# A change to a kernel

A Trainium2 kernel in Tile. Each change is traced through the code before it is run; then its result is given, and at the end why.

## The inputs

From the reference program:

~~~python
D_MODEL = 2048
BATCH = 1
SEQ = 256
DEPTH = 2
GRID_W = 64
N_MIXERS = 2
HEAD_DIM = 128
A_HEADS = 16
A_KV_HEADS = 4
ROPE_THETA = 10000.0
A_Q_BLOCK = 128
A_QKV_WIDTH = (A_HEADS + 2 * A_KV_HEADS) * HEAD_DIM
B_GROUPS = ((128, 1), (512, 4), (2048, 16))
B_HEADS_PER_GROUP = 8
B_Q_BLOCK = 64
B_WIDTH = len(B_GROUPS) * B_HEADS_PER_GROUP * HEAD_DIM
B_QKV_WIDTH = 3 * B_WIDTH
REL_BUCKETS = 32
REL_MAX_DISTANCE = 1024
D_FF = 5632
CONV_WIDTH = 3
EPS = 1e-6
NEG_INF = -1e30
N_A_LAYERS = (DEPTH + 1) // 2
N_B_LAYERS = DEPTH // 2
kernel_name = "hybrid_axial_gqa_dilated_convffn_encoder"
_drawn_inputs = setup_inputs
def setup_inputs(seed: int = 0) -> dict:
    key = jax.random.key(seed)
    ks = jax.random.split(key, 16)
    f32 = jnp.float32
    nrm = lambda k, shape, sc: jax.random.normal(k, shape, f32) * sc
    return {
        "x": jax.random.normal(ks[0], (BATCH, SEQ, D_MODEL), f32),
        "a_w_qkv": nrm(ks[1], (N_A_LAYERS, D_MODEL, A_QKV_WIDTH), D_MODEL ** -0.5),
        "a_w_o": nrm(ks[2], (N_A_LAYERS, A_HEADS * HEAD_DIM, D_MODEL), (A_HEADS * HEAD_DIM) ** -0.5),
        "a_q_gain": 1.0 + nrm(ks[3], (N_A_LAYERS, HEAD_DIM), 0.02),
        "a_k_gain": 1.0 + nrm(ks[4], (N_A_LAYERS, HEAD_DIM), 0.02),
        "b_w_qkv": nrm(ks[5], (N_B_LAYERS, D_MODEL, B_QKV_WIDTH), D_MODEL ** -0.5),
        "b_w_o": nrm(ks[6], (N_B_LAYERS, B_WIDTH, D_MODEL), B_WIDTH ** -0.5),
        "rel_bias": nrm(ks[7], (REL_BUCKETS, len(B_GROUPS) * B_HEADS_PER_GROUP), 0.5),
        "mix_norm": 1.0 + nrm(ks[8], (DEPTH, D_MODEL), 0.02),
        "ffn_norm": 1.0 + nrm(ks[9], (DEPTH, D_MODEL), 0.02),
        "w_up": nrm(ks[10], (DEPTH, D_MODEL, 2 * D_FF), D_MODEL ** -0.5),
        "conv_w": nrm(ks[11], (DEPTH, CONV_WIDTH, 2 * D_FF), CONV_WIDTH ** -0.5),
        "conv_b": nrm(ks[12], (DEPTH, 2 * D_FF), 0.01),
        "w_down": nrm(ks[13], (DEPTH, D_FF, D_MODEL), D_FF ** -0.5),
        "final_norm": 1.0 + nrm(ks[14], (D_MODEL,), 0.02),
    }
def setup_inputs(seed=0):
    import zlib
    import numpy as np
    out = dict(_drawn_inputs(seed))
    spreads = {}
    factors = {'a_q_gain': 8.0,
     'a_k_gain': 8.0,
     'mix_norm': 8.0,
     'conv_b': 5.507,
     'final_norm': 21.625,
     'ffn_norm': 4.929,
     'rel_bias': 3.565}
    for name, (base, spread) in spreads.items():
        noise = np.random.default_rng([zlib.crc32(name.encode()), seed]).standard_normal(out[name].shape)
        drawn = base * np.exp(spread * noise) if base else spread * noise
        out[name] = __import__('jax').numpy.asarray(drawn.astype(out[name].dtype))
    for name, factor in factors.items():
        out[name] = (out[name] * factor).astype(out[name].dtype)
    return out
~~~

## The kernel

This version passes the check below. Parts that the changes do not touch are left out, as marked.

~~~python
from contextlib import ExitStack
import concourse.bass as bass
import concourse.tile as tile
from concourse import mybir
from concourse._compat import with_exitstack
F32 = mybir.dt.float32
F32R = mybir.dt.float32r
AF = mybir.ActivationFunctionType
ALU = mybir.AluOpType
AX = mybir.AxisListType
P = 128
D = 2048
NT = 256
NKT = D // P
EPS = 1e-6
NPAIR = 11
NROW = 32 * NPAIR
HALVES = ((0, 6), (6, 11))
# ... lines 19 to 24 stand in the diff
@with_exitstack
def tile_encoder(ctx: ExitStack, tc: tile.TileContext, x, xT, w_a, w_ao, q_gain, k_gain, w_b, w_bo,
                 rel_bias, gains, w_up, conv, w_down, final_norm, rope, ident_c, onehot, out):
    nc = tc.nc
    PS = bass.MemoryType.PSUM
    cpool = ctx.enter_context(tc.tile_pool(name="cpool", bufs=1))
    hpool = ctx.enter_context(tc.tile_pool(name="hpool", bufs=1))
    spool = ctx.enter_context(tc.tile_pool(name="spool", bufs=1))
    small = ctx.enter_context(tc.tile_pool(name="small", bufs=2))
    accp = ctx.enter_context(tc.tile_pool(name="accp", bufs=4, space=PS))
    psp = ctx.enter_context(tc.tile_pool(name="psp", bufs=4, space=PS))
    dpool = ctx.enter_context(tc.tile_pool(name="dpool", bufs=1, space=bass.MemoryType.DRAM))
    ident = cpool.tile([P, P], F32, name="ident")
    gain = cpool.tile([P, 4, NKT], F32, name="gain")
    nhalf = cpool.tile([P, 8], F32, name="nhalf")
    act0 = cpool.tile([P, 8], F32, name="act0")
    nc.gpsimd.memset(nhalf, -0.5)
    nc.scalar.dma_start(gain, gains)
# ... lines 43 to 49 stand in the diff
        return f"{s}_{uid[0]}"
    def ps_tile():
        return psp.tile([P, 512], F32, tag="ps", name=nm("ps"))
    turn = [0]
    def copy(o, i):
        turn[0] ^= 1
        if turn[0]:
            nc.scalar.activation(o, i, AF.Copy)
        else:
            nc.vector.tensor_copy(o, i)
    pending, spare, beside = [], [], []
    def start(gen):
        if next(gen, StopIteration) is not StopIteration:
            pending.append(gen)
    def step(mid=False):
# ... lines 65 to 67 left out
        while pending:
            if next(pending[0], StopIteration) is not StopIteration:
                return
            pending.pop(0)
        if spare and next(spare[0], StopIteration) is StopIteration:
            spare.pop(0)
# ... lines 74 to 79 left out
    def raw_tile():
        count[0] += 1
        if extra[0] and count[0] % 3 == 0:
            pool, tags = extra[0]
            tags.append(tags.pop(0))
# ... lines 85 to 88 left out
    def feed(accs, lhs, kg, wap, first, last, by_m=False, pieces=1, mid=None, begun=()):
        raws, w = [], 2048 // pieces
        for i in range(max(pieces, 2)):
            if pieces < 4 or i % 2 == 0:
                raws.append(raw_tile())
# ... lines 94 to 99 left out
        def mms(order):
            for m, kt in order:
                (wh, wl), j = hls[kt // 2], kt % 2
                xh, xl = lhs[4 * kg + kt][:2]
                st, sp = first and kt == 0 and m not in begun, last and kt == 3
                xh, xl = of_m(xh, m), of_m(xl, m)
                nc.tensor.matmul(accs[m], xh, wh[:, j, :], start=st, stop=False)
# ... lines 107 to 109 left out
        for s in range(2):
# ... lines 111 to 113 left out
            with tc.high_priority(offset=AHEAD):
                for i in range(max(pieces // 2, 1)):
                    c = slice(i, i + 1) if pieces == 4 else slice(0, 2)
                    nc.scalar.activation(wh[:, c], r[:, c], AF.Copy)
                    nc.vector.tensor_tensor(wl[:, c], r[:, c], wh[:, c].bitcast(F32), ALU.subtract)
            hls.append((wh, wl))
            if not by_m:
                for kt in (2 * s, 2 * s + 1):
                    mms([(m, kt) for m in range(2)])
                    step(kt % 2 == 0)
        if by_m:
            mms([(m, kt) for m in range(2) for kt in range(4)])
    def new_acc():
        return [accp.tile([P, 512], F32, tag="acc", name=nm("acc")) for _ in range(2)]
    def project(w, n, lhs, kgs, by_m=False):
        accs = new_acc()
        for i, kg in enumerate(kgs):
            end = i == len(kgs) - 1
            feed(accs, lhs, kg, w[n, kg], i == 0, end, by_m and end)
        return accs
    def fast_unit(acc, pick, wap0, wap1, begun, end, spot):
# ... lines 135 to 139 left out
        t1, t2, t4 = (spot(i) for i in range(3))
        sums = {3: (t1, b11, b12), 5: (b12, b12, b22), 7: (t2, t1, b22), 6: (t4, t2, b21)}
        for i, (q, r) in enumerate(((1, b11), (2, b21), (3, b22), (5, t1), (7, b12), (6, t2), (4, t4))):
# ... lines 143 to 150 left out
            for j in range(2):
                st = q not in begun and j == 0
# ... lines 153 to 176 left out
    def pair(wd, ns, lhs, order, spot, folds, post, hurry=0, ready=None):
        (a2, a4), (a3, a8) = new_acc(), new_acc()
        acc, begun = {2: a2, 3: a3, 4: a4, 8: a8}, set()
        sides = [a2, a4], [a3, a8]
        fasts = [kg for kg, side in order if side is None]
        added = []
        def finish(side):
            add_residual(sides[side], ns[side])
            added.append(side)
        def closing():
            yield from fold(acc, *ns, *folds())
            for side in range(2 if post else 0):
                yield
                while side not in added:
                    yield
                post(ns[side])
        for i, (kg, side) in enumerate(order):
            while ready is not None and kg not in ready:
                step()
            if side is None:
                if kg == fasts[0]:
                    while beside:
                        step(True)
                    while ready is not None and "u" not in ready:
                        step()
                    acc.update({q: ps_tile() for q in (1, 5, 6, 7)})
                later = {s for _, s in order[i + 1:]}
                end = [q for q, s in ((1, None), (5, None), (6, None), (7, None), (2, 0), (4, 0), (3, 1))
                       if not later & {None, s}]
                fast_unit(acc, lhs[-1 - kg], wd[ns[0], kg], wd[ns[1], kg], begun, end, spot)
                if kg == fasts[-1]:
                    beside.append(closing())
                    if 0 not in later:
                        finish(0)
                continue
            mine = ((2, 4), (3, 8))[side]
            end = not any(s in (side, None) for _, s in order[i + 1:])
            feed(sides[side], lhs, kg, wd[ns[side], kg], not begun.issuperset(mine), end,
                 begun=[m for m in range(2) if mine[m] in begun])
            begun.update(mine)
            for _ in range(hurry):
                if pending:
                    step()
            if end:
                finish(side)
# ... lines 222 to 273 left out
    def split_in_order(hi, lo, src):
        tc.keep_in_program_order(nc.scalar.activation(hi, src, AF.Copy))
        tc.keep_in_program_order(nc.vector.tensor_tensor(lo, src, hi.bitcast(F32), ALU.subtract))
# ... lines 277 to 283 left out
        nc.scalar.activation(hi, src, AF.Copy, scale=sc)
# ... lines 285 to 288 left out
        (lh, ll), (rh, rl) = lhsT, rhs
# ... lines 290 to 295 left out
    def pair_tile(pool, shape, tag, bufs=1, whole=False):
# ... lines 297 to 302 left out
    def pair_slot(kt, shape, dt=F32, name="pr"):
        return hpool.tile(shape, dt, tag=f"a{kt // 2}", name=nm(name))
    def new_slots(kts):
        slots = {}
        for kt in kts[::2]:
# ... lines 308 to 315 left out
    def quad_tile(pool, tag, bufs=1):
        return pool.tile([P, 4, 8, 32], F32, tag=tag, name=nm("quad"), bufs=bufs)
    def wide_tile(pool, tag, bufs=1):
        return pool.tile([P, 8, P], F32, tag=tag, name=nm("wide"), bufs=bufs)
    def quad_T(quad, at, src):
        nc.vector.transpose(quad[:, :, at, :], src.rearrange("p (x c t) -> p c x t", c=4, t=32))
    def quad_move(o, quad, qcs=QC):
# ... lines 323 to 330 left out
    def quad_place(o, quad, i0, i1):
        for i in range(i0, i1):
            q, c = QC[i]
            dst, src = o[32 * c:32 * c + 32, :, 32 * q:32 * q + 32], quad[32 * q:32 * q + 32, c]
# ... lines 335 to 338 left out
    def late_transpose(hT, n, g, pool, tag, new_quad):
# ... lines 340 to 343 left out
        if n < 3:
            quad = new_quad()
            for m in range(2):
                quad_T(quad, slice(m, 8, 2), h[:, m, n * 512:(n + 1) * 512])
# ... lines 348 to 356 left out
        space, quad_tag, wide_tag = next_space[0]
        src = h[:, :, n * 512:(n + 1) * 512]
        quad, o = quad_tile(space, *quad_tag), wide_tile(space, *wide_tag)
        for m in range(2):
            quad_T(quad, slice(m, 8, 2), src[:, m])
        quad_move(o, quad, BY_POOL)
        yield
        for q, c in BY_ACT:
            nc.scalar.activation(o[32 * c:32 * c + 32, :, 32 * q:32 * q + 32], quad[32 * q:32 * q + 32, c], AF.Copy)
        for q, c in BY_DVE:
            rows, cols = slice(32 * q, 32 * q + 32), slice(32 * c, 32 * c + 32)
            nc.vector.transpose(o[cols, :, rows].rearrange("p (j m) t -> p j m t", m=2),
                                src[rows].rearrange("p m (j c) -> p j m c", c=P)[:, :, :, cols])
# ... lines 370 to 375 left out
    def rsqrt_mean(dst, ss, n, eps=EPS):
        w = ss.shape[-1]
        ms = small.tile([P, w], F32, tag="ms", name=nm("ms"))
        nc.vector.tensor_scalar(ms, ss, 1.0 / n, eps, op0=ALU.mult, op1=ALU.add)
# ... lines 380 to 383 left out
    for _ in range(NWARM):
        nc.tensor.matmul(wps, warm[:, 0, :P], warm[:, 0, :], start=True, stop=True)
    def finish_rstd(ss):
        tot = small.tile([P, 2], F32, tag="tot", name=nm("tot"))
        nc.vector.tensor_reduce(tot, ss, axis=AX.X, op=ALU.add)
        rstd = small.tile([P, 2], F32, tag="rstd", name=nm("rstd"))
        rsqrt_mean(rstd, tot, D)
        return rstd
    def add_residual(accs, n):
        for m in range(2):
            hs = h[:, m, n * 512:(n + 1) * 512]
            nc.vector.tensor_tensor(hs, accs[m], hs, ALU.add)
    def new_ss():
        return small.tile([P, 2, 4], F32, tag="ss", name=nm("ss"))
    def junk_of(pool):
        return lambda: pool.tile([P, 512], F32, tag="junk", name=nm("junk"))
    def load_taps(l):
# ... lines 401 to 405 left out
        def turn():
# ... lines 407 to 412 left out
        return cw, turn()
    def evac_scaled(pool, accs, rstd, bufs=2):
        o = pool.tile([P, 2, 512], F32, tag="stg", name=nm("stg"), bufs=bufs)
        for m in range(2):
            nc.scalar.activation(o[:, m, :], accs[m], AF.Copy, scale=rstd[:, m:m + 1])
        return o
    def ffn(l, hT, ss_in, cw, g_next, last, side=None):
        with tc.tile_pool(name=nm("fpool"), bufs=1) as fp:
            junk = junk_of(fp)
            next_space[0] = fp, ("quad", 2), ("cv", 1)
            quad_tile(fp, "quad", 2)
            wide_tile(fp, "cv")
            fp.tile([P, 6, 2, P], F32R, tag="sx", name=nm("sx"), bufs=2)
# ... lines 426 to 428 left out
            part = small.tile([P, 2], F32, tag="part", name=nm("part"), bufs=1)
            hTn, ss = {}, new_ss()
            fins = []
            def fin(c0, c1):
                return fins[c0 // 512][:, c0 % 512:(c1 - 1) % 512 + 1]
            def load_fin():
                for n in range(4):
                    fins.append(hpool.tile([P, 512], F32, tag=f"x{n}", name=nm("fin")))
                    nc.gpsimd.dma_start(fins[n], final_norm[n * 512:(n + 1) * 512].partition_broadcast(P))
            def tap(n, j, i):
# ... lines 439 to 495 stand in the diff
                turned(s, blk[1], blk[0] - NPAIR in (HALVES[0][1] - 1, NPAIR - 1))
# ... lines 497 to 508 stand in the diff
                    if hf == 1:
                        plain_too(k0, 20 + 2 * fast.index(k0 // 4), *parts)
                    ready.add(k0 // 4)
                    yield
# ... lines 513 to 549 stand in the diff
                yield from act_split(value)
            def next_u():
                us.append(us.pop(0))
                return us[0]
            kgs = list(range(4))
            ready = set()
            for hf, (p0, p1) in enumerate(HALVES):
                slots = {}
                ready.clear()
                new_us()
                fast = (1, 2)
                last_value = None
# ... lines 562 to 570 stand in the diff
                        va = project2(w_up[l], 0, NPAIR, hT, kgs, 1, gate_done)
                    else:
                        gate_done(project(w_up[l], p, hT, kgs))
                        va = project(w_up[l], NPAIR + p, hT, kgs)
                    start(value_gen(va, value, gate, last_value))
                    last_value = value
                    if p == 1 and side is not None:
                        spare.append(side())
                start(flush(last_value))
                def post(n):
                    if hf == 1 and last:
                        for m in range(2):
                            hs = h[:, m, n * 512:(n + 1) * 512]
                            nc.scalar.activation(junk(), hs, AF.Square, accum_out=ss[:, m, n:n + 1])
                            nc.gpsimd.tensor_tensor(hs, hs, fin(n * 512, (n + 1) * 512), ALU.mult)
                        if n == 2:
                            nc.vector.tensor_reduce(part, ss[:, :, :3], axis=AX.X, op=ALU.add)
                            nc.vector.tensor_scalar(part, part, 1.0 / D, EPS, op0=ALU.mult, op1=ALU.add)
                    elif hf == 1:
                        sumsq_cols(ss, n, junk)
                        start(late_transpose(hTn, n, g_next, fp, "cg", lambda: quad_tile(fp, "quad", 2)))
                def done(accs, n):
                    add_residual(accs, n)
                    post(n)
                def square_into(hs, sc):
                    nc.vector.scalar_tensor_tensor(junk()[:, :hs.shape[-1]], hs, 1.0, hs, ALU.mult, ALU.mult,
                                                   accum_out=sc)
                def root(sc, base):
                    ms = small.tile([P, 1], F32, tag="ms", name=nm("ms"))
                    nc.vector.tensor_scalar(ms, sc, 1.0 / D, base, op0=ALU.mult, op1=ALU.add)
                    r = small.tile([P, 1], F32, tag="rstd", name=nm("rstd"))
# ... lines 602 to 604 left out
                def put(m, c0, c1, how, r):
                    hs = h[:, m, c0:c1]
                    if how == "fin":
                        nc.vector.scalar_tensor_tensor(hs, hs, r, fin(c0, c1), ALU.mult, ALU.mult)
                    elif how == "act":
                        nc.scalar.activation(hs, hs, AF.Copy, scale=r)
                    else:
                        nc.vector.tensor_scalar(hs, hs, r, None, op0=ALU.mult)
                def send(m, c0, c1, eng):
                    eng.dma_start(outv[m, :, c0:c1], h[:, m, c0:c1])
                def first_out(acc):
                    hs = h[:, 0, 1536:]
                    nc.vector.tensor_tensor(hs, acc, hs, ALU.add)
# ... lines 618 to 624 left out
                def last_out(acc, parts):
                    hs = h[:, 1, 1536:]
                    nc.vector.tensor_tensor(hs, acc, hs, ALU.add)
                    s2 = small.tile([P, 2], F32, tag="s2", name=nm("s2"), bufs=1)
                    ha, hb = hs[:, :NT], hs[:, NT:]
                    nc.vector.tensor_tensor(ha, parts[0], ha, ALU.add)
                    square_into(ha, s2[:, 0:1])
                    base = small.tile([P, 1], F32, tag="base", name=nm("base"), bufs=1)
                    nc.vector.tensor_scalar(base, s2[:, 0:1], 1.0 / D, part[:, 1:2], op0=ALU.mult, op1=ALU.add)
                    nc.gpsimd.tensor_tensor(ha, ha, fin(1536, 1536 + NT), ALU.mult)
                    nc.vector.tensor_tensor(hb, parts[1], hb, ALU.add)
# ... lines 636 to 641 left out
                    put(1, 1024, 1536 + NT, "dve", r)
                    send(1, 1024, 1536, nc.sync)
                    put(1, 1536 + NT, 2048, "fin", r)
                    send(1, 1536, 2048, nc.sync)
                np_ = p1 - p0
                wd = w_down[l][:, p0:p1]
                extra[0] = fp, ["raw2"]
                if last and hf == 1:
                    load_fin()
                rest = [kg for kg in range(np_) if kg not in fast]
                both = {kg: [(kg, 0), (kg, 1)] for kg in rest}
                f0, f1 = ([(kg, None)] for kg in fast)
                if hf == 0:
                    for ns in (0, 1), (2, 3):
                        pair(wd, ns, slots, both[0] + both[3] + [(4, 0)] + f0 + [(4, 1), (5, 0)] + f1 + [(5, 1)], spot, folds,
                             None, 3 * (ns[0] == 0), ready)
                    continue
                accs = new_acc()
                for kg in range(np_):
                    while kg not in ready:
                        step()
                    feed(accs, slots, kg, wd[0, kg], kg == 0, kg == np_ - 1)
                    for _ in range(3):
# ... lines 665 to 671 stand in the diff
                    project_last(wd, 3, slots, list(range(np_)), first_out, last_out)
                else:
                    done(project(wd, 3, slots, list(range(np_))), 3)
            assert not spare
            extra[0] = None
        return hTn, ss
    def out_proj(w, slots, kgs, late, g_next, junk, pool, tag, new_quad, cuts=(), units=None):
        hTn, ss = {}, new_ss()
        def post(n):
            sumsq_cols(ss, n, junk)
            start(late_transpose(hTn, n, g_next, pool, tag, new_quad))
        def done(accs, n):
            add_residual(accs, n)
            post(n)
        if units:
            fast, own, tmp, spot, folds, raws = units
            done(project2(w, 0, 1, slots, kgs, late, lambda a: done(a, 0), None, cuts,
                          [lambda kg=kg: recombined(kg, slots, own, tmp) for kg in fast]), 1)
            extra[0] = raws
            both = {kg: [(kg, 0), (kg, 1)] for kg in sorted(kgs) if kg not in fast}
            (k0, k1, k2, k3), (f0, f1) = both, fast
            pair(w, (2, 3), slots, both[k0] + both[k1] + [(f0, None)] + both[k2] + [(f1, None)] + both[k3],
                 spot, folds, post)
# ... lines 695 to 697 left out
        done(project2(w, 0, 1, slots, kgs, late, lambda a: done(a, 0), None, cuts), 1)
        for n in (2, 3):
            done(project(w, n, slots, kgs), n)
        return hTn, ss
    def recombined(kg, slots, own, tmp):
        (hi0, lo0), (hi1, lo1) = ([slots["t", kt][:, o::2, :] for o in range(2)] for kt in (4 * kg, 4 * kg + 2))
        r, st = tmp(), tmp()
        for b, (hi, lo) in enumerate(((hi0, lo0), (hi1, lo1))):
            yield
            nc.vector.tensor_tensor(r[:, 2 * b:2 * b + 2], hi.bitcast(F32), lo.bitcast(F32), ALU.add)
        v = r.rearrange("p (b j) (m t) -> p b j m t", b=2, m=2)
        s = st.rearrange("p i (j t) -> p i j t", j=2)
        a11, a21, a12, a22 = v[:, 0, :, 0], v[:, 0, :, 1], v[:, 1, :, 0], v[:, 1, :, 1]
        for o, x, y in ((0, a21, a22), (2, a21, a11), (1, a11, s[:, 0]), (3, a12, s[:, 1])):
            if o in (0, 1):
                yield
            nc.vector.tensor_tensor(s[:, o], x, y, ALU.subtract)
        yield
        hi, lo = own(kg)
        split_in_order(hi, lo, st)
        hi, lo = (t.rearrange("p i (j t) -> p i j t", j=2) for t in (hi, lo))
        pick = {1: (hi0[:, :, :P], lo0[:, :, :P]), 2: (hi1[:, :, :P], lo1[:, :, :P]), 4: (hi1[:, :, P:], lo1[:, :, P:])}
        for q, i in ((5, 0), (6, 1), (7, 2), (3, 3)):
            pick[q] = hi[:, i], lo[:, i]
        slots[-1 - kg] = pick
    def evac_split(pool, accs, rstd, whole=None):
        hi, lo = pair_tile(pool, [P, 2, 512], "v") if whole is None else (whole, None)
        for m in range(2):
            split_scaled(hi[:, m, :], lo if lo is None else lo[:, m, :], accs[m], rstd[:, m:m + 1])
        return hi, lo
    def heads_T(o, s):
        for hp in range(2):
# ... lines 730 to 732 left out
            for j in range(2):
                for m in range(2):
                    i = 2 * hp + j
                    nc.tensor.transpose(t[:, j * NT + m * P:j * NT + (m + 1) * P],
                                        s[:, m, i * P:(i + 1) * P], ident)
            hi, lo = (v[:, 2 * hp:2 * hp + 2, :].rearrange("p a c -> p (a c)") for v in o)
            with tc.high_priority(offset=AHEAD):
                split(hi, lo, t)
    def heads_T_dve(o, s, pool, tag):
        hi, lo = o
        t = hi if lo is None else pool.tile([P, 4, NT], F32, tag=tag, name=nm("tT"))
# ... lines 744 to 748 left out
        if lo is not None:
            split(hi, lo, t)
    def mixer_a():
        with tc.tile_pool(name="apool", bufs=1) as ap:
# ... lines 753 to 759 left out
            def tables():
                nc.sync.dma_start(rp, rope)
                for i, (nme, g) in enumerate((("k", k_gain), ("q", q_gain))):
# ... lines 763 to 765 left out
                    st = ap.tile([P, 2, P], F32, name="st_" + nme)
# ... lines 767 to 774 left out
            def load_xT(n):
# ... lines 776 to 778 left out
                def prep(j):
                    kt = 4 * n + j
# ... lines 781 to 811 left out
            def qk_post(accs, which, keep, scale=1.0, spread=False):
                s = evac_scaled(ap, accs, rstd[0], 1)
                ct, st = tabs[which]
# ... lines 815 to 819 left out
                for m in range(2):
                    if not spread:
                        nc.scalar.activation(sq[:, m, :], accs[m], AF.Square, scale=rstd[0][:, m:m + 1])
                    else:
                        for a in range(4):
                            nc.scalar.activation(junk()[:, :P], accs[m][:, a * P:(a + 1) * P], AF.Square,
                                                 scale=rstd[0][:, m:m + 1], accum_out=ssq[:, 4 * m + a:4 * m + a + 1])
# ... lines 827 to 842 left out
            slots = {}
# ... lines 844 to 857 left out
            cw, turn = load_taps(0)
# ... lines 859 to 867 left out
            def weigh(g, ro, rq, rqv, qT):
# ... lines 869 to 871 left out
                for i in range(4):
# ... lines 873 to 880 left out
                    nc.vector.tensor_tensor(mx, mx, rqv[:, :, i], ALU.mult)
                    if i % 2 == 0:
                        both = pair_slot(4 * g + i, [P, 4, NT])
                    pr = both[:, i % 2 * 2:i % 2 * 2 + 2]
                    l = small.tile([P, 2], F32, tag="l", name=nm("l"), bufs=3)
                    for m in range(2):
                        nc.scalar.activation(pr[:, m, :], s[:, m * NT:(m + 1) * NT], AF.Exp,
                                             bias=mx[:, m:m + 1], scale=rq[:, 4 * m + i:4 * m + i + 1],
                                             accum_out=l[:, m:m + 1])
                    nc.vector.reciprocal(l, l)
                    if (g, i) in ((3, 2), (3, 3)):
                        for m in range(2):
                            nc.scalar.activation(pr[:, m, :], pr[:, m, :], AF.Copy, scale=l[:, m:m + 1])
                    else:
                        nc.gpsimd.tensor_tensor(pr, pr, l[:, :, None].to_broadcast([P, 2, NT]), ALU.mult)
                    prs.append(pr)
                    if i % 2:
# ... lines 898 to 900 left out
                        beside.append(gen)
            def times_v(g, i, pTs):
# ... lines 903 to 906 left out
                slots.update(new_slots((at, at + 1)))
                for j, pT in enumerate((first, second)):
                    yield
                    ot = ps_tile()[:, :NT]
                    o = ot.rearrange("p (m c) -> p m c", m=2)
                    pT = tuple(t.rearrange("p (m k) c -> p k m c", m=2) for t in pT)
                    for kt in range(2):
                        mm3(o, v, pT, (slice(None), kt, slice(g * P, (g + 1) * P)), (slice(None), kt), kt == 0, kt == 1)
                    split(*slots[at + j], ot)
            def new_pT():
                return pair_tile(ap, [P, 4, P], "pT", 4)
            def turn_pair(i, prs):
                quad = pair_slot(16 + i, [P, 4, 8, 32], name="quad")
                for j in range(2):
                    yield
                    quad_T(quad, slice(4 * j, 4 * j + 4), prs[j].rearrange("p m c -> p (m c)"))
                return quad
            def by_transfer(g, i, prs):
                quad = yield from turn_pair(i, prs)
                there = dpool.tile([P, 4, 256], F32, tag="there", name=nm("there"), bufs=3)
                nc.gpsimd.dma_start(there, quad.rearrange("p c x t -> p c (x t)"))
# ... lines 928 to 931 left out
                o = pair_slot(20 + i, [P, 4, 8, 32], name="wide")
                for c in range(4):
                    nc.sync.dma_start(o[32 * c:32 * c + 32].rearrange("a q x t -> a q (x t)"),
                                      bass.AP(tensor=there.tensor, offset=there.offset + 256 * c,
                                              ap=[[1024, 32], [32768, 4], [1, 256]]))
                for _ in range(4 if g < 2 else 3):
                    yield
                def pTs():
                    for j in range(2):
                        pT = new_pT()
                        split_in_order(*(t.rearrange("p x (q t) -> p q x t", q=4) for t in pT),
                                       o[:, :, 4 * j:4 * j + 4, :])
                        yield pT
                yield from times_v(g, i, pTs())
            def by_copies(g, i, prs):
                quad = yield from turn_pair(i, prs)
                o = pair_slot(20 + i, [P, 8, P], name="wide")
                quad_move(o, quad)
                for _ in range(3):
                    yield
                def pTs():
                    for j in range(2):
                        pT = new_pT()
                        split_in_order(*pT, o[:, 4 * j:4 * j + 4])
                        yield pT
                yield from times_v(g, i, pTs())
            def by_identity(g, i, prs):
                def pTs():
                    for j in range(2):
                        t = ps_tile().rearrange("p (x c) -> p x c", c=P)
                        for m in range(2):
                            for kt in range(2):
                                nc.tensor.transpose(t[:, 2 * m + kt, :], prs[j][:, m, kt * P:(kt + 1) * P], ident)
                        pT = new_pT()
                        split(*pT, t)
                        yield pT
                yield
                yield
                yield from times_v(g, i, pTs())
            for g in range(4):
                start(attend(g, project(w_a, g, hT, kgs)))
            return *out_proj(w_ao, slots, kgs, 1, 1, junk, ap, "t2",
                             lambda: pair_slot(16, [P, 4, 8, 32], name="quad"), (2,)), cw
    scr = dpool.tile([24, 1024], F32, name="scr")
# ... lines 976 to 987 stand in the diff
            for _ in range(2):
                yield
            t = ps_tile()
            for part in (rh, rl):
                nc.tensor.matmul(t[:24, :], part, oh[:, c * 512:(c + 1) * 512], start=part is rh, stop=part is rl)
            nc.vector.tensor_copy(ln[:24, (1 - c) * 512:(2 - c) * 512][:, ::-1], t[:24, :])
        yield
        nc.gpsimd.dma_start(scr, ln[:24, :])
    def mixer_b(hT, ss_in):
        with tc.tile_pool(name="bpool", bufs=1) as bp:
# ... lines 998 to 1002 left out
            slots = {}
            kgs = list(range(4))
            btg = bp.tile([P, 2, 4, P], F32, tag="btg", name="btg")
            def lines(first, start, n=4):
                return bass.AP(tensor=scr.tensor, offset=scr.offset + first * 1024 + start - (P - 1),
                               ap=[[1, P], [1024, n], [1, P]])
            def biases(hf, g):
                if g == 0:
                    bt0 = [bp.tile([P, 2, 2, NT], F32, tag=f"e{n}", name=nm("bt0")) for n in range(2)]
                    for n in range(2):
                        for m in range(2):
                            for b in range(2):
                                rho, sig = divmod(255 + b - m, 2)
                                nc.gpsimd.dma_start(bt0[n][:, :, m, b * P:(b + 1) * P],
                                                    lines(4 * hf + 2 * n, 1023 - sig * 256 - rho, 2))
                    return [bt0[i // 2][:, i % 2].rearrange("p m (b c) -> p m b c", b=2)[:, :, :, ::-1]
                            for i in range(4)]
                bt = btg[:, g - 1]
                nc.gpsimd.dma_start(bt, lines(8 * g + 4 * hf, 1023 - 256 * (g + 1) - 127))
                return [bt[:, None, i, ::-1].to_broadcast([P, 2, P]) for i in range(4)]
# ... lines 1023 to 1033 stand in the diff
                    yield
                    yield from heads_T_dve(kT, ks, bp, "vl")
                def s_gen(g, accs, kT, bts, nmx=nmx, lsum=lsum, nmv=nmv, probs=probs, e=e):
                    qs = evac_scaled(bp, accs, rstd)
                    qT = pair_tile(bp, [P, 4, NT], "qT", 1, g > 0)
                    yield
                    yield
                    yield from heads_T_dve(qT, qs, bp, "vl")
                    W = NT if g == 0 else P
                    for i in range(4):
                        yield
                        s = ps_tile()
                        for m in range(2):
                            ks_ = (allp, i) if g == 0 else (allp, i, slice(m * P, (m + 1) * P))
                            mm3(s[:, m * W:(m + 1) * W], qT, kT, (allp, i, slice(m * P, (m + 1) * P)), ks_,
                                True, True)
                        lg = bp.tile([P, 2, NT], F32, tag="lg", name=nm("lg"), bufs=2)
# ... lines 1051 to 1054 left out
                        nc.vector.scalar_tensor_tensor(lgb, sv, SCALE, bts[i], ALU.mult, ALU.add)
                        nc.vector.tensor_reduce(nmv[:, g, :, i], lgv, axis=AX.X, op=ALU.max, negate=True)
                        sl = (2 * g + 1) * 4 + i
                        if i % 2 == 0:
                            both = pair_slot(sl, [P, 4, NT])
                        if g == 0:
                            pr = [both[:, i % 2 * 2 + m] for m in range(2)]
                        else:
                            pt = both[:, i % 2 * 2]
                            pr = [pt[:, :P], pt[:, P:], pt]
                        for m in range(2):
                            c = 4 * m + i
                            nc.scalar.activation(pr[m], lg[:, m, :W], AF.Exp, bias=nmx[:, g, c:c + 1],
                                                 accum_out=lsum[:, g, c:c + 1])
                        probs.append(pr)
                    if g < 2:
                        return
                    mn = small.tile([P, 8], F32, tag="mn", name=nm("mn"))
                    nc.vector.tensor_tensor(mn, nmx[:, 0, :], nmx[:, 1, :], ALU.min)
                    nc.vector.tensor_tensor(mn, mn, nmx[:, 2, :], ALU.min)
                    nc.vector.tensor_tensor(e, mn[:, None, :].to_broadcast([P, 3, 8]), nmx, ALU.subtract)
                    nc.scalar.activation(e, e, AF.Exp)
                    nc.vector.tensor_tensor(lsum, lsum, e, ALU.mult)
                    nc.vector.tensor_tensor(mn, lsum[:, 0, :], lsum[:, 1, :], ALU.add)
                    nc.vector.tensor_tensor(mn, mn, lsum[:, 2, :], ALU.add)
                    nc.vector.reciprocal(mn, mn)
                    nc.vector.tensor_tensor(e, e, mn[:, None, :].to_broadcast([P, 3, 8]), ALU.mult)
                vs = {}
                def value_stage(hf=hf, probs=probs, e=e, vs=vs):
                    turned, pTs, outs = {}, {}, {}
                    def turn_heads(quad, n, heads, first):
                        for i in heads:
                            if n < 2:
                                pr, at = probs[i], 4 * (i - first)
                                for m in range(2):
                                    nc.vector.tensor_scalar(pr[m], pr[m], e[:, 0, 4 * m + i:4 * m + i + 1], None,
                                                            op0=ALU.mult)
                                    quad_T(quad, slice(at + m, at + 4, 2), pr[m])
                            else:
# ... lines 1094 to 1096 left out
                                tc.keep_in_program_order(nc.vector.tensor_tensor(prv, prv, by_head, ALU.mult))
                                quad_T(quad, slice(2 * i, 2 * i + 2), pr)
                    def place(quad, n):
# ... lines 1100 to 1104 left out
                        if n < 2:
                            for i in range(2):
                                turned[0, 2 * n + i] = o[:, 4 * i:4 * i + 4].rearrange("p x c -> p (x c)")
                        else:
                            for i in range(4):
                                turned[n - 1, i] = o[:, 2 * i:2 * i + 2].rearrange("p x c -> p (x c)")
                    def new_quad():
                        return quad_tile(bp, "stg", 2)
                    def round_head(i):
                        both = bp.tile([P, 2, 2 * NT], F32R, tag="pT", name=nm("pT"), bufs=2)
                        pTs[i] = hi, lo = both[:, 0], both[:, 1]
                        src = turned.pop((0, i))
                        tc.keep_in_program_order(nc.scalar.activation(hi, src, AF.Copy))
                        nc.vector.tensor_tensor(lo, src, hi.bitcast(F32), ALU.subtract)
                    def times_v(g, heads):
                        for i in heads:
                            if i % 2 == 0:
                                outs[g] = ps_tile()
                            o = outs[g][:, i % 2 * NT:(i % 2 + 1) * NT]
                            pT = pTs.pop(i) if g == 0 else turned.pop((g, i))
                            for kt in range(2):
                                sel = (allp, kt, slice(i * P, (i + 1) * P))
                                if g == 0:
                                    mm3(o, vs[g], pT, sel, (allp, slice(kt * NT, (kt + 1) * NT)), kt == 0, kt == 1)
# ... lines 1129 to 1183 left out
            def spot(i):
                t = ("vh", 1) if i == 0 else ("pT", 2)
                return bp.tile([P, 2, 512], F32, tag=t[0], name=nm("sum"), bufs=t[1])
            def folds():
# ... lines 1188 to 1223 left out
    return rope, np.eye(P, dtype=np.float32), oh
# ... lines 1225 to 1227 left out
def kernel(**inputs):
# ... lines 1229 to 1238 left out
    ins = [
# ... lines 1240 to 1259 left out
    for name, v in ins:
        v = np.ascontiguousarray(v)
        arrays[f"in_{name}_dram"] = v
        args.append(nc.dram_tensor(f"in_{name}_dram", v.shape, mybir.dt.from_np(v.dtype), kind="ExternalInput").ap())
    args.append(nc.dram_tensor("out_0_dram", (NT, D), F32, kind="ExternalOutput").ap())
# ... lines 1265 to 1268 left out
~~~

## The check

Each version is built for the chip and then run in the instruction-level simulator with its race detector on. The run must end, and the outputs must be finite and agree with the reference within bounds. A version can fail by a data race, a semaphore race, a deadlock, NaN or inf, wrong values, a read of memory that it has not written, or a refusal by the build. The simulator fills memory that was never written with NaN and refuses most reads of bytes that still belong to an earlier tile. Tile gives a tile its slot at its first write; tiles of one tag take their slots in the order in which the code first writes them, while other ready work may be reordered; a deadlock over slots is found when the kernel is built.

## Change 1, to the kernel above

~~~diff
--- before.py
+++ after.py
@@ -19,6 +19,7 @@
 SCALE = 128.0 ** -0.5
 NRAW, NHL = 4, 4
 AHEAD = 60
+SPACE = 24
 NWARM = 11
 QC = [(q, c) for q in range(4) for c in range(4)]
 BY_POOL, BY_ACT, BY_DVE = QC[:7], QC[7:13], QC[13:]
@@ -43,7 +44,7 @@
     nc.scalar.activation(act0, nhalf, AF.Copy)
     nc.gpsimd.dma_start(ident, ident_c)
     h = hpool.tile([P, 2, D], F32, name="h")
-    small.tile([P, 8], F32, name="space", bufs=1)
+    small.tile([P, SPACE], F32, name="space", bufs=1)
     uid = [0]
     def nm(s):
         uid[0] += 1
@@ -439,57 +440,67 @@
                 k = 16 * n + 4 * (0, 2, 1, 3)[i] + j
                 return cw[:, k:k + 1]
             def u_tile(i):
-                return fp.tile([P, 4 * 2 * 129], F32, tag=f"u{i}", name=nm("u"))
+                return fp.tile([P, 4 * 264], F32, tag=f"u{i}", name=nm("u"))
             us = []
             def spot(i):
                 return u_tile(i)[:, :1024].rearrange("p (a c) -> p a c", a=2)
             def folds():
                 return [fp.tile([P, 2, 512], F32, tag=t, name=nm("fold")) for t in ("stg", "st")]
             def new_us():
-                us[:] = [u_tile(i).rearrange("p (j m t) -> p j m t", j=4, m=2) for i in range(3)]
-                for u in us:
-                    nc.gpsimd.memset(u[:, :, 0, P:], 0.0)
-            def halves(v):
-                return v.rearrange("p (m t) -> p m t", m=2)
+                us[:] = [u_tile(i).rearrange("p (q j t) -> p q j t", q=4, j=4) for i in range(3)]
+            def by_m(c, j):
+                return c[:, :, j].rearrange("p q (m t) -> p q m t", m=2)[:, :, :, :32]
+            def whole(c):
+                return c.rearrange("p q j (m t) -> p (q j m) t", m=2)[:, :, :32]
             def conv(blk):
                 n, u, c = blk
                 for j in range(4):
-                    tc.keep_in_program_order(nc.scalar.activation(
-                        halves(c[:, j]), u[:, j, :, :P], AF.Identity, bias=tap(n, j, 3), scale=tap(n, j, 1)))
+                    plain = u[:, :, j, 1:65].rearrange("p q (m t) -> p q m t", m=2)[:, :, ::-1]
+                    tc.keep_in_program_order(nc.scalar.activation(by_m(c, j), plain, AF.Identity, bias=tap(n, j, 3),
+                                                                  scale=tap(n, j, 1)))
                     if j == 1:
                         yield
-                flat = u.rearrange("p j m t -> p j (m t)")
                 for j in range(4):
-                    cj = halves(c[:, j])
+                    cj = c[:, :, j, :65]
                     for i, o in ((0, 0), (2, 1)):
-                        nc.vector.scalar_tensor_tensor(cj, halves(flat[:, j, o:o + NT])[:, ::-1], tap(n, j, i), cj,
-                                                       ALU.mult, ALU.add)
+                        nc.vector.scalar_tensor_tensor(cj, u[:, :, j, o:o + 65], tap(n, j, i), cj, ALU.mult, ALU.add)
                     if j == 1:
                         yield
             def turned(s, u, by_act=False):
-                quad = quad_tile(fp, "quad", 2)
+                quad = fp.tile([P, 4, 4, 66], F32, tag="quad", name=nm("quad"), bufs=2)
+                nc.gpsimd.memset(quad[:, :, :, ::65], 0.0)
                 for m in range(2):
-                    quad_T(quad, slice(m, 8, 2), s[:, m])
-                for i, (q, c) in enumerate(QC):
-                    o = u[32 * c:32 * c + 32, :, :, 32 * q:32 * q + 32]
-                    src = quad[32 * q:32 * q + 32, c].rearrange("p (j m) t -> p j m t", m=2)
-                    if i % 2 == 0 or not by_act:
-                        nc.gpsimd.tensor_copy(o, src)
-                    else:
-                        nc.scalar.activation(o, src, AF.Copy)
+                    nc.vector.transpose(quad[:, :, :, 33 - 32 * m:65 - 32 * m],
+                                        s[:, m].rearrange("p (j c t) -> p c j t", c=4, t=32))
+                if by_act:
+                    for i, (q, c) in enumerate(QC):
+                        o, src = u[32 * c:32 * c + 32, q], quad[32 * q:32 * q + 32, c]
+                        if i % 2 == 0:
+                            nc.gpsimd.tensor_copy(o, src)
+                        else:
+                            nc.scalar.activation(o, src, AF.Copy)
+                else:
+                    there = dpool.tile([P, 4, 264], F32, tag="turn", name=nm("turn"), bufs=3)
+                    nc.gpsimd.dma_start(there, quad.rearrange("p c j t -> p c (j t)"))
+                    for c in range(4):
+                        nc.gpsimd.dma_start(u[32 * c:32 * c + 32].rearrange("p q j t -> p q (j t)"),
+                                            bass.AP(tensor=there.tensor, offset=there.offset + 264 * c,
+                                                    ap=[[1056, 32], [33792, 4], [1, 264]]))
+                nc.gpsimd.tensor_copy(u[:, :3, :, 65], u[:, 1:, :, 33])
+                nc.gpsimd.tensor_copy(u[:, 1:, :, 0], u[:, :3, :, 32])
             def gate_gen(accs, blk, value):
                 s = evac_scaled(fp, accs, rstd, 1)
                 yield
                 if value is None:
                     turned(s, blk[1])
                     return
+                turned(s, blk[1])
+                yield
                 yield from product(value)
-                with tc.issue_after(value[4].pop()):
-                    turned(s, blk[1])
-            def product(value, eng=nc.gpsimd):
-                n, u, cv, cg, made, _, _ = value
+            def product(value):
+                n, u, cv, cg = value[:4]
                 yield from conv((n, u, cv))
-                made.append(eng.tensor_tensor(cv, cg, cv, ALU.mult).ins)
+                nc.vector.tensor_tensor(whole(cv), whole(cg), whole(cv), ALU.mult)
             def value_gen(accs, blk, gate, last):
                 s = evac_scaled(fp, accs, rstd, 1)
                 yield
@@ -497,12 +508,12 @@
                 for _ in range(1 if last else 4):
                     yield
                 yield from conv(gate)
-                nc.scalar.activation(gate[2], gate[2], AF.Silu)
+                nc.scalar.activation(whole(gate[2]), whole(gate[2]), AF.Silu)
                 if last is not None:
                     yield
                     yield from act_split(last)
             def act_split(value):
-                slots, k0 = value[5:]
+                slots, k0 = value[4:]
                 cv = value[2]
                 if k0 // 4 in fast:
                     slots[-1 - k0 // 4], *parts = combined(cv, k0)
@@ -513,37 +524,41 @@
                     return
                 for j in range(4):
                     hi, lo = slots[k0 + j]
-                    tc.keep_in_program_order(nc.scalar.activation(hi, cv[:, j, :], AF.Copy))
-                    nc.vector.tensor_tensor(lo, cv[:, j, :], hi.bitcast(F32), ALU.subtract)
+                    ho, lo = (t.rearrange("p (m q t) -> p q m t", m=2, q=4) for t in (hi, lo))
+                    tc.keep_in_program_order(nc.scalar.activation(ho, by_m(cv, j), AF.Copy))
+                    nc.vector.tensor_tensor(lo, by_m(cv, j), ho.bitcast(F32), ALU.subtract)
                     if j == 1:
                         yield
                 ready.add(k0 // 4)
+            def by_q(t):
+                return t.rearrange("p j (q t) -> p j q t", q=4)
             def combined(cv, k0):
-                v = cv.rearrange("p (b j) (m t) -> p b j m t", b=2, m=2)
+                v = cv.rearrange("p q j (m t) -> p j m q t", m=2)[:, :, :, :, :32]
                 st = fp.tile([P, 4, 2, P], F32, tag="st", name=nm("st"))
-                a11, a21, a12, a22 = v[:, 0, :, 0], v[:, 0, :, 1], v[:, 1, :, 0], v[:, 1, :, 1]
-                for o, x, y in ((0, a21, a22), (2, a21, a11), (1, a11, st[:, 0]), (3, a12, st[:, 1])):
-                    nc.vector.tensor_tensor(st[:, o], x, y, ALU.subtract)
+                s = [by_q(st[:, i]) for i in range(4)]
+                a11, a21, a12, a22 = v[:, :2, 0], v[:, :2, 1], v[:, 2:, 0], v[:, 2:, 1]
+                for o, x, y in ((0, a21, a22), (2, a21, a11), (1, a11, s[0]), (3, a12, s[1])):
+                    nc.vector.tensor_tensor(s[o], x, y, ALU.subtract)
                 own = [pair_slot(k0 + 2 * i, [P, 4, 2, P], F32R, "s") for i in range(2)]
                 sx = fp.tile([P, 6, 2, P], F32R, tag="sx", name=nm("sx"), bufs=2)
                 hA, lA, hB, lB = sx[:, 0:2], sx[:, 2:4], sx[:, 4], sx[:, 5]
                 split_in_order(*own, st)
-                split_in_order(hA, lA, v[:, :, :, 0])
-                split_in_order(hB, lB, a22)
+                split_in_order(*(by_q(t.rearrange("p b j t -> p (b j) t")) for t in (hA, lA)), v[:, :, 0])
+                split_in_order(by_q(hB), by_q(lB), a22)
                 pick = {1: (hA[:, 0], lA[:, 0]), 2: (hA[:, 1], lA[:, 1]), 4: (hB, lB)}
                 for q, i in ((5, 0), (6, 1), (7, 2), (3, 3)):
                     pick[q] = own[0][:, i], own[1][:, i]
                 return pick, v, sx
             def plain_too(k0, spot, v, sx):
                 c = pair_slot(spot, [P, 2, 2, P], F32R, "c")
-                split_in_order(c[:, 0], c[:, 1], v[:, 0, :, 1])
+                split_in_order(by_q(c[:, 0]), by_q(c[:, 1]), v[:, :2, 1])
                 for kt in range(4):
                     b, j = divmod(kt, 2)
                     one = (sx[:, 4, j], sx[:, 5, j]) if b else (c[:, 0, j], c[:, 1, j])
                     slots[k0 + kt] = (sx[:, b, j], one[0]), (sx[:, 2 + b, j], one[1])
             def flush(value):
                 yield
-                yield from product(value, nc.vector)
+                yield from product(value)
                 ready.add("u")
                 yield
                 yield
@@ -562,9 +577,9 @@
                 for p in range(p0, p1):
                     k0 = 4 * (p - p0)
                     slots.update(new_slots(range(k0, k0 + 4)))
-                    cg = fp.tile([P, 4, NT], F32, tag="cg", name=nm("cg"))
-                    cv = fp.tile([P, 4, NT], F32, tag="cv", name=nm("cv"))
-                    gate, value = (p, next_u(), cg), (NPAIR + p, next_u(), cv, cg, [], slots, k0)
+                    cg = fp.tile([P, 4, 4, 66], F32, tag="cg", name=nm("cg"))
+                    cv = fp.tile([P, 4, 4, 66], F32, tag="cv", name=nm("cv"))
+                    gate, value = (p, next_u(), cg), (NPAIR + p, next_u(), cv, cg, slots, k0)
                     def gate_done(accs, gate=gate, last_value=last_value):
                         start(gate_gen(accs, gate, last_value))
                     if p == 0:
@@ -665,7 +680,11 @@
                         if pending:
                             step()
                 done(accs, 0)
-                pair(wd, (1, 2), slots, both[0] + f0 + both[3] + f1 + both[4], spot, folds, post, 0, ready)
+                if last:
+                    order = both[0] + f0 + both[3] + f1 + both[4]
+                else:
+                    order = both[0] + both[3] + f0 + [(4, 0)] + f1 + [(4, 1)]
+                pair(wd, (1, 2), slots, order, spot, folds, post, 0, ready)
                 if last:
                     while beside:
                         step(True)
@@ -976,12 +995,12 @@
     def bias_lines():
         oc, oh, ln = (pair_slot(kt, [P, 1024], dt, t) for kt, t, dt in ((18, "oc", F32), (20, "oh", F32R), (22, "ln", F32)))
         nc.gpsimd.dma_start(oc, onehot)
-        rb = small.tile([P, 24], F32, name="rb", bufs=1)
+        rb = pair_slot(16, [P, 24], F32, "rb")
         nc.gpsimd.memset(rb, 0.0)
         nc.gpsimd.memset(rb[32:33, :], -1e30)
         nc.gpsimd.dma_start(rb[:32, :], rel_bias)
         nc.gpsimd.tensor_copy(oh, oc)
-        rh, rl = (small.tile([P, 24], F32R, name=t, bufs=1) for t in ("rh", "rl"))
+        rh, rl = (pair_slot(kt, [P, 24], F32R, t) for kt, t in ((14, "rh"), (12, "rl")))
         nc.gpsimd.tensor_copy(rh, rb)
         nc.gpsimd.tensor_tensor(rl, rb, rh.bitcast(F32), ALU.subtract)
         for c in range(2):
@@ -1023,11 +1042,11 @@
             cw, turn = load_taps(1)
             allp = slice(None)
             for hf in range(2):
-                nmx = small.tile([P, 3, 8], F32, tag="nmx", name=nm("nmx"))
-                lsum = small.tile([P, 3, 8], F32, tag="lsum", name=nm("lsum"))
+                nmx = small.tile([P, 3, 8], F32, tag="nmx", name=nm("nmx"), bufs=1)
+                lsum = small.tile([P, 3, 8], F32, tag="lsum", name=nm("lsum"), bufs=1)
                 nmv = nmx.rearrange("p g (m a) -> p g m a", m=2)
                 probs = []
-                e = small.tile([P, 3, 8], F32, tag="e", name=nm("e"))
+                e = small.tile([P, 3, 8], F32, tag="e", name=nm("e"), bufs=1)
                 def k_gen(accs, kT):
                     ks = evac_scaled(bp, accs, rstd)
                     yield
~~~

### Trace

1. The hunks in order.
- `SPACE = 24`: the filler tile `space` in `small` grows from 8 to 24 columns.
- `u_tile`: tags `u0..u2` go from 1032 to 1056 floats, viewed as `[P, q4, j4, 66]`. The memset in `new_us` is removed. `by_m` and `whole` are new views.
- `conv`: the activation writes `by_m(c, j)`. The two taps work on `c[:, :, j, :65]`.
- `turned`: `quad` becomes `[P,4,4,66]` with a memset of `::65`. A DRAM route (tag `turn`, 3 bufs) is added, with two halo copies on GpSimd.
- `gate_gen` and `product`: the order changes, `issue_after` goes, and the multiply moves to VectorE.
- `Silu`, `act_split`, `combined` and `plain_too` use the new views.
- `cg` and `cv` become `[P,4,4,66]`.
- `pair` gets a new `order` when not `last`.
- `rb`, `rh` and `rl` move to `pair_slot` 16, 14 and 12.
- `nmx`, `lsum` and `e` get `bufs=1`.

2. Token order. The old taps read `halves(flat[:, j, o:o + NT])[:, ::-1]`, with `flat` = [m0 0..127, pad, m1 0..127, pad].
- Tap 0 with o=0 gives output m0 the values `flat[128:256]` = pad, m1[0..126], that is m1[t-1]. Output m1 gets m0[t].
- Tap 2 with o=1 gives output m0 the values m1[t], and output m1 the values m0[t+1], ending in the pad.
- So token = 2t+m, and the new code must reproduce these four pairings.

3. New layout of `u`. `quad[:, :, :, 33 - 32 * m:65 - 32 * m]` puts m=0 in columns 33..64 and m=1 in columns 1..32. `memset(quad[:, :, :, ::65], 0.0)` writes columns 0 and 65. That covers 2+32+32 = 66 columns, so `quad` is fully written before either route reads it.

The source is `[p, c, j, t]` with channel 128j+32c+t. After the 32×32 block transpose, `quad[32q+a, c, j, ·+b]` holds channel 128j+32c+a of row 32q+b. Moving `quad[32q:, c]` to `u[32c:, q]` puts channel 32c+a on the partition and row block q in the free dimension.

4. DRAM route. `there` is `[128, 4, 264]`, with a row of 1056 floats. The pattern `[[1056,32],[33792,4],[1,264]]` at offset 264c reads row 32q+a, block c, since 33792 = 32·1056. For c=3 the last element is 792+32736+101376+263 = 135167 = 128·1056−1, which is in bounds.

The Trainium skill, DMA: Bandwidth & Descriptors, warns that one queue does not order a write DMA before a dependent read DMA. The order must come from Tile's dependency on `there.tensor`. The read names that tensor, with an offset inside the tile, and Tile places waits from a tile's access history. How the builder treats a hand-built pattern is not printed, so no fault can be drawn from it. Neither side casts, and PSUM is not involved.

5. Halo copies.
- `u[:, :3, :, 65] = u[:, 1:, :, 33]` gives m0[32(q+1)] for q=0..2. For q=3 the memset zero stays, which is the end pad.
- `u[:, 1:, :, 0] = u[:, :3, :, 32]` gives m1[32q−1] for q=1..3. For q=0 the zero stays.

Both run after all of `u` is written, and they read columns 32 and 33 and write columns 0 and 65. The zeros from the removed `new_us` memset now arrive through `quad`.

6. Values in `conv`. `by_m(c, j)` splits 66 as (m=2, t=33) and keeps `:32`, so m0 sits at columns 0..31 and m1 at columns 33..64. `plain` is `u[..., 1:65]` split 2×32 and reversed on m, so m0 takes columns 33..64 and m1 takes columns 1..32. The centre tap is right.
- Tap 0, o=0: c column x takes u column x. Columns 0..31 take halo, m1[0..30], which is m1[t−1]. Columns 33..64 take m0[t].
- Tap 2, o=1: c column x takes u column x+1. Columns 0..31 take m1[t]. Columns 33..64 take u 34..65, which is m0[t+1] ending in the halo.

All four pairings of step 2 hold in the kept columns.

7. Who writes column 32 of `c`? `cj = c[:, :, j, :65]` spans columns 0..64 and is both output and second input: `scalar_tensor_tensor(cj, u[:, :, j, o:o + 65], tap(n, j, i), cj, ALU.mult, ALU.add)`. The only earlier writer in `conv` is the activation into `by_m(c, j)`, which covers columns 0..31 and 33..64 and skips column 32.

`cg` and `cv` are fresh tiles on every trip: `cg = fp.tile([P, 4, 4, 66], F32, tag="cg", name=nm("cg"))`. The diff adds no memset for either, and its only new memset targets `quad`.

First trip: l=0, hf=0, p=0. `value_gen` runs `yield from conv(gate)` with `gate = (0, u, cg)`. Four activations write 4×64 columns for each j. Then j=0, i=0 reads `cg[:, :, 0, :65]`, including flat float offsets 264q+32 = 32, 296, 560 and 824 on all 128 partitions. No instruction of this tile has written those bytes.

They are either never written or belong to an earlier tile. Tag `cv` is shared with `wide_tile(fp, "cv")`, tag `cg` is passed to `late_transpose`, and `fpool` opens after `apool` closes, so it may lie over its bytes. From p=1 on, with one buffer per tag, column 32 still belongs to the previous `cg` or `cv`. The read is a read of unwritten memory on every schedule.

8. Would it show as NaN instead? `whole`, `by_m` and `combined`'s `v` all cut to `:32` of each 33, so column 32 never reaches `Silu`, the product or a matmul operand. A NaN fill there would stay in the junk column. The visible event is the read itself.

9. Views downstream. `whole` merges (q j m) with strides 264, 66 and 33, which nest evenly. `ho` is `p q m t` over `(m q t)`, which restores the 256-token order. In `combined`, `v[:, :2, 0]` is b=0, m=0, matching the old `v[:, 0, :, 0]`. Each operand has at most three free dimensions, and the pairs agree in shape.

10. Generator order. `gate_gen` now turns the gate before `product(value)`. The three `us` rotate gate p, value p, gate p+1, so the `u` being overwritten is that of gate p−1's predecessor, value p−2, already consumed by an earlier `product`. Value p−1's `u`, which this `product` still needs, is a different slot.

11. New `order`: (0,0),(0,1),(3,0),(3,1),f0,(4,0),f1,(4,1).
- At (4,0) the later set holds `None`, so `end` is false.
- At f1, later = {1}, so `end` holds 1,5,6,7,2,4, and `finish(0)` runs because 0 is not in later.
- At (4,1), `end` is true and `finish(1)` runs.

Both sides are added once, which is what `closing` waits for.

12. `rb`, `rh` and `rl` take tags a8, a7 and a6, distinct from a9, a10 and a11 of `oc`, `oh` and `ln`. Each is written before its read. Whether those tags are free when `side()` runs, and whether `bufs=1` on `nmx`, `lsum` and `e` can close a slot cycle across `hf`, depends on lines left out. The SBUF total cannot be formed. The growth is 96 to 128 bytes per partition on each of about seven buffers, partly offset in `small`.

13. Weighing. A build refusal for space or a slot deadlock would come earlier, but no printed line shows one. The read of column 32 of `cg` in step 7 is certain on every schedule and comes in the first FFN's convolution. The version is expected to stop there, on a read of bytes that the tile has not written.

Verdict before the run: it reads memory that it has not written, or goes out of bounds (chance of passing: 12 in 100).

### Result

The version read memory that it had not written, or went out of bounds.

~~~text
RuntimeError: Attempt to read data for sbuf tensor cg_551_2640 (id: 493) accessed memory that's potentially conflicting with
  - vl_96_549 (line 300, id: 108)
~~~

## Trying a fix

Step 7 found this fault. `cg_551_2640` is the tile whose column 32 the first tap reads; `vl_96_549`, made at line 300, is the earlier tile still holding those bytes. Since `conv` serves both `cg` and `cv`, writing that column there repairs both.

~~~diff
--- before.py
+++ after.py
@@ -455,4 +455,5 @@
             def conv(blk):
                 n, u, c = blk
+                nc.gpsimd.memset(c[:, :, :, 32], 0.0)
                 for j in range(4):
                     plain = u[:, :, j, 1:65].rearrange("p q (m t) -> p q m t", m=2)[:, :, ::-1]
~~~

The memset writes column 32 of all sixteen (q, j) rows; the activations write the rest of columns 0 to 64, so both taps read written bytes. The junk column never leaves the tile. No space is added. The memset becomes the first write of each `cg` and `cv`, at the same place in code order, so a slot deadlock is unlikely. A later race or value fault hidden by the stop remains possible. Chance of passing: 74 in 100.

The patched version passed the check.

The patched version passes, so the read of column 32 was the fault that stopped the run; the pass covers both tiles, and the patched version was not run on a chip. The memset only quiets the check: the kept columns come out as before. It gives up no part of the change and adds one small GpSimd write per `conv`. Limiting both taps to kept columns would also avoid the read, but was not run.

## Why change 1 failed

The check's rule decides: most reads of bytes that still belong to an earlier tile are refused, and this one was. Before the change, the activation into `halves(c[:, j])` covered the whole of `cj`, which protected the same taps. The memset changes no result: the taps are elementwise, and `whole`, `by_m` and `v` in `combined` drop column 32, so by the code only the checker objects.

The trace in hindsight. The verdict before the run was right, and step 7 decided it: "No instruction of this tile has written those bytes". The result settles step 8's doubt: the bytes belonged to an earlier tile, and the read was refused. Step 10 holds: with three slots, gate p takes value p−2's `u`, and the slot still needed, value p−1's, is different. Steps 4 and 12 rested on code not printed; the patched version leaves the lines that they discuss alone and passes, so neither space nor a slot cycle stops the build, and the DRAM route and step 11's new `order` pass in the simulator.

To carry over. When a change gives a tile a padded layout, list the columns that its earlier writers cover against the columns that each later instruction reads, in-place accumulates included. For most reads, a skipped column must either be written under the new tile before it is read, even if its value is later discarded, or be left out of the read.
